# A change to a kernel

A Trainium2 kernel in Tile. Each change is traced through the code before it is run; then its result is given, and at the end why.

## The inputs

From the reference program:

~~~python
D_MODEL = 1024
BATCH = 1
SEQ = 1024
DEPTH = 1
RET_HEADS = 4
RET_DK = 256
RET_DV = 512
RET_CHUNK = 128
RET_QK_W = RET_HEADS * RET_DK
RET_V_W = RET_HEADS * RET_DV
ATT_GROUPS = ((128, 1), (512, 4), (2048, 16))
N_ATT_GROUPS = len(ATT_GROUPS)
ATT_HEADS_PER_GROUP = 4
ATT_HEAD_DIM = 128
ATT_GROUP_W = ATT_HEADS_PER_GROUP * ATT_HEAD_DIM
N_ATT_HEADS = N_ATT_GROUPS * ATT_HEADS_PER_GROUP
REL_BUCKETS = 32
REL_MAX_DIST = 2048
D_FF = 4 * D_MODEL
N_BRANCHES = 2
RMS_EPS = 1e-6
GN_EPS = 1e-5
ROPE_BASE = 10000.0
IN_SIZES = ([RET_QK_W, RET_QK_W, RET_V_W, RET_V_W]
            + [ATT_GROUP_W] * (3 * N_ATT_GROUPS)
            + [D_MODEL] * N_BRANCHES)
IN_COLS = sum(IN_SIZES)
IN_OFFSETS = [sum(IN_SIZES[:i + 1]) for i in range(len(IN_SIZES) - 1)]
kernel_name = "hybrid_retention_dilated_attn_block"
_drawn_inputs = setup_inputs
def setup_inputs(seed: int = 0) -> dict:
    key = jax.random.key(seed)
    ks = jax.random.split(key, 18)
    nrm = jax.random.normal
    f32 = jnp.float32
    return {
        "x": nrm(ks[0], (BATCH, SEQ, D_MODEL), f32),
        "c": nrm(ks[1], (BATCH, D_MODEL), f32),
        "w_ada": nrm(ks[2], (DEPTH, D_MODEL, 6 * D_MODEL), f32) * D_MODEL ** -0.5,
        "b_ada": nrm(ks[3], (DEPTH, 6 * D_MODEL), f32) * 0.02,
        "norm1_g": 1.0 + 0.02 * nrm(ks[4], (DEPTH, D_MODEL), f32),
        "w_in": nrm(ks[5], (DEPTH, D_MODEL, IN_COLS), f32) * D_MODEL ** -0.5,
        "rel_bias": nrm(ks[6], (REL_BUCKETS, N_ATT_HEADS), f32) * 0.5,
        "ret_gn_g": 1.0 + 0.02 * nrm(ks[7], (DEPTH, RET_V_W), f32),
        "ret_gn_b": 0.02 * nrm(ks[8], (DEPTH, RET_V_W), f32),
        "w_ret_out": nrm(ks[9], (DEPTH, RET_V_W, D_MODEL), f32) * RET_V_W ** -0.5,
        "w_att_out": nrm(ks[10], (DEPTH, ATT_GROUP_W, D_MODEL), f32) * ATT_GROUP_W ** -0.5,
        "w_o": nrm(ks[11], (DEPTH, D_MODEL, D_MODEL), f32) * D_MODEL ** -0.5,
        "norm2_g": 1.0 + 0.02 * nrm(ks[12], (DEPTH, D_MODEL), f32),
        "w_ff1": nrm(ks[13], (DEPTH, D_MODEL, D_FF), f32) * D_MODEL ** -0.5,
        "w_ff2": nrm(ks[14], (DEPTH, D_FF, D_MODEL), f32) * D_FF ** -0.5,
        "norm_f_g": 1.0 + 0.02 * nrm(ks[15], (D_MODEL,), f32),
    }
def setup_inputs(seed=0):
    import zlib
    import numpy as np
    out = dict(_drawn_inputs(seed))
    spreads = {}
    factors = {'norm1_g': 5.291,
     'ret_gn_g': 21.418,
     'ret_gn_b': 21.525,
     'norm2_g': 13.749,
     'norm_f_g': 21.063,
     'rel_bias': 14.762}
    for name, (base, spread) in spreads.items():
        noise = np.random.default_rng([zlib.crc32(name.encode()), seed]).standard_normal(out[name].shape)
        drawn = base * np.exp(spread * noise) if base else spread * noise
        out[name] = __import__('jax').numpy.asarray(drawn.astype(out[name].dtype))
    for name, factor in factors.items():
        out[name] = (out[name] * factor).astype(out[name].dtype)
    return out
~~~

## The kernel

This version passes the check below. Parts that the changes do not touch are left out, as marked.

~~~python
import itertools
import math
from contextlib import ExitStack
import numpy as np
import concourse.bass as bass
import concourse.tile as tile
from concourse import mybir
from concourse._compat import with_exitstack
F32 = mybir.dt.float32
F32R = mybir.dt.float32r
AF = mybir.ActivationFunctionType
ALU = mybir.AluOpType
# ... lines 13 to 111 left out
def block_kernel(ctx, tc, io, stop=None, dbg=None):
# ... lines 113 to 168 left out
    ORDER = ("11", "s1", "s3", "s2", "12", "22", "s4")
# ... lines 170 to 235 left out
        def run(self, items, sums, before=lambda q, n: None, after=lambda q, n: None, ahead=lambda q, n: False,
                rate=lambda q: 9, between=lambda q, n: None):
# ... lines 238 to 758 left out
    def u_place(i, part, j):
        name = f"uw{part}{i}{j}"
        return whl.tile([P, 1024], F32R, tag="w" + part, name=name) if i % 2 == 0 else x4(name, F32R)
    def u_block(i, blk, j):
        s, b = USEQ[i][0], ("11", "12", "21", "22").index(blk)
# ... lines 764 to 853 left out
    def more_values(ahead):
# ... lines 855 to 872 left out
        def pair_load(q):
            for part in (1, 2):
                a_load(q, part)
# ... lines 876 to 894 left out
        for i in range(len(USEQ)):
# ... lines 896 to 912 left out
            for p in range(4):
# ... lines 914 to 923 left out
                if i == last:
                    BA.prep((0, ORDER[p]))
# ... lines 926 to 956 left out
                t = x4(f"xa{name}{m}", F32R)
                XA[name, m] = t[:, :512], t[:, 512:]
            hi, lo = XA[name, m]
            nc.scalar.copy(hi, r)
            late_low(lambda lo=lo, r=r, hi=hi: nc.vector.tensor_sub(lo, r, fv(hi)))
    r_pairs = [("r", t, h) for h in range(H) for t in "qk"]
    a_pairs = [("a", g, p) for p in range(2) for g in range(3)]
    g_pairs = [("g", i) for i in range(len(GATES) // 2)]
    k_pairs = [("k", 2, p) for p in range(2)]
    s_pairs = [("s", i) for i in range(H * 3 // 4)]
    PAIRS = [{"r": r_pairs, "a": a_pairs, "g": g_pairs, "k": k_pairs, "s": s_pairs}[i].pop(0)
             for i in "rargrarkrargrarkgagasss"]
    MOD0 = 16 * len(ORDER) + 4
    NA = len(PAIRS)
    OA = {}
    def a_load(q, part):
        pair = PAIRS[q]
        src = io[{"g": "w_gate2", "a": "w_aq", "k": "w_ak2", "s": "w_rg2"}.get(pair[0]) or f"w_r{pair[1]}"]
        i = 2 * pair[1] + pair[2] if pair[0] == "a" else pair[-1]
        if q == 0 or q % 2 == 0 and part == 2:
            r = x4(f"wa{q}{part}")
        else:
            r = wraw.tile([P, 1024], F32, tag="raw", name=f"wa{q}{part}")
        nc.sync.dma_start(r, src[2 * i + part - 1])
        BA.raw[q, part] = r
    def a_place(kind, name):
        return x4(name, F32R) if kind == "x" else whl.tile([P, 1024], F32R, tag=kind, name=name)
    def a_two(name):
        t = x4(name)
        return t.rearrange("p (a b) -> p a b", a=2)
    pairs = {}
    def a_temps(name, i):
        if i == 0:
            pairs[name] = a_two(name)
        return pairs[name][:, i]
    def a_out(q, n, x, y=None):
        pair = PAIRS[q]
        if q not in OA:
            OA[q] = [x4(f"qa{q}{i}") for i in range(2)]
        i, t = int(n[0]) - 1, int(n[1]) - 1
        o, view = OA[q][i][:, 512 * t:512 * t + 512], lambda z: z
        if pair[0] in "ak" and pair[1] == 1:
            o = OA[q][i].rearrange("p (r n i) -> p r n i", r=4, n=2)[:, :, t, :]
            view = lambda z: z.rearrange("p (i r) -> p r i", r=4)
        elif pair[0] in "ak" and pair[1] == 2:
            o = OA[q][i].rearrange("p (r i) -> p r i", r=8)[:, :, 64 * t:64 * t + 64]
            view = lambda z: z.rearrange("p (i r) -> p r i", r=8)
        f = {"g": AF.Sigmoid, "s": AF.Silu}.get(pair[0], AF.Copy)
        if y is None:
            nc.scalar.activation(o, view(x), f)
        else:
            (nc.vector.tensor_add if n == "12" else nc.vector.tensor_sub)(o, view(x), view(y))
            if pair[0] in "gs":
                nc.scalar.activation(o, o, f)
        if n in ("12", "21"):
            if pair[0] == "g":
                dst = gate_d[GATES[2 * pair[1] + i]]
            elif pair[0] == "a":
                dst = aq_d[pair[2], pair[1], i]
            elif pair[0] == "k":
                dst = ak_d[pair[2], i]
            elif pair[0] == "s":
                dst = srg_d[2 * pair[1] + i]
            else:
                return
            nc.sync.dma_start(dst, OA[q][i])
    def rotate(q):
        _, t, h = PAIRS[q]
        u, v = BA.t[q]
        for hf in range(2):
            hs = slice(512 * hf, 512 * hf + 512)
            x1, x2, cos, sin = OA[q][0][:, hs], OA[q][1][:, hs], cs[:, 0, hs], cs[:, 1, hs]
            for f, o, x, y in ((nc.vector.tensor_mul, u, x2, sin), (nc.vector.tensor_mul, v, x1, sin),
                               (nc.vector.tensor_mul, x1, x1, cos), (nc.vector.tensor_mul, x2, x2, cos),
                               (nc.vector.tensor_sub, x1, x1, u), (nc.vector.tensor_add, x2, x2, v)):
                f(o, x, y)
                yield
        for i in range(2):
            nc.sync.dma_start(qk_d[h][:, 2 * (t == "k") + i], OA[q][i])
    gate_d = [dram.tile([P, S], F32, name=f"gated{i}") for i in range(16)]
# ... lines 1037 to 1044 stand in the diff
            t = cs[:, i % 2]
            if i > 1:
                m = G1 + i - 2
                nc.vector.scalar_tensor_tensor(t, t, 1.0, cb, op0=ALU.mult, op1=ALU.mult, accum_out=mods[:, m:m + 1])
            if i < NV:
                nc.sync.dma_start(t, io["w_ada"][G1 + i])
            if i == NV + 1:
                m = mods[:, G1:G1 + NV]
                nc.vector.tensor_add(m, m, vec[:, VC_BADA + G1:VC_BADA + G1 + NV])
    def queries_keys(ahead):
        for _ in range(4):
            copy_block()
        sums = [(q, n) for q in range(NA) for n in ORDER][4:]
        def before(q, n):
            if n == ORDER[0] and q + 2 < NA:
                for part in (1, 2):
                    a_load(q + 2, part)
        turns = []
        def after(q, n):
            if q == 0 and n == "22":
                gn_signs()
            if q == 3 and n == "22":
                nc.sync.dma_start(decay, io["decay"])
            if n in ("s1", "s2", "12"):
                copy_block()
            if turns:
                next(turns[0], None) or None
            if n == ORDER[-1] and PAIRS[q][0] == "r":
# ... lines 1073 to 1079 stand in the diff
            if q == NA - 1 and n == "12":
                v_base_load(0)
            if q == NA - 1 and n in ("12", "22"):
                v_w(0, int(n == "22"))
                v_low(0, int(n == "22"))
        BA.run([(q, n) for q in range(NA) for n in ORDER], sums, before, after, lambda q, n: n == "s2", lambda q: 1 if q == 0 else 2)
        while turns:
            drain(turns.pop())
        values(ahead)
    VPLAN = {"11": ("11", 1, "a"), "12": ("21", 1, "b"), "s1": ("t1", 1, "c"), "s2": ("t2", -1, "a"),
             "s3": ("t3", -1, "a"), "22": ("t4", -1, "a"), "s4": ("22", 1, "c")}
    VSEQ = [(hp, n) for hp in range(2) for n in VPLAN if n not in ("11", "12")]
    V = {"post": []}
    def v_place(i, part, j):
        name = f"vw{part}{i}{j}"
        return whl.tile([P, 1024], F32R, tag="w" + part, name=name) if i % 3 == 1 else x4(name, F32R)
    def v_load(i):
        hp, n = VSEQ[i]
        for j in range(2):
            lo = V["w", i, j] = v_place(i, "l", j)
            nc.sync.dma_start(fv(lo), wv_d[n][2 * hp + j])
    def v_w(i, j):
        lo, hi, sign = V["w", i, j], v_place(i, "h", j), float(VPLAN[VSEQ[i][1]][1])
        nc.scalar.activation(hi, fv(lo), AF.Copy, scale=sign)
        V["w", i, j] = hi, lo
        V["low", i, j] = lo, hi, sign
    def v_low(i, j):
        lo, hi, sign = V.pop(("low", i, j))
        if sign > 0:
            nc.vector.tensor_sub(lo, fv(lo), fv(hi))
        else:
            nc.vector.scalar_tensor_tensor(lo, fv(lo), -1.0, fv(hi), op0=ALU.mult, op1=ALU.subtract)
    def v_mm(i, p):
        hp, n = VSEQ[i]
        x, _, bank = VPLAN[n]
        new = n == "s1"
        if new:
            V["ps", bank, p] = ps_s(f"v{bank}{hp}{p}")
        for m in range(4):
            xh, xl = (t[:, p * P:p * P + P] for t in XA[x, m])
            wh, wl = (t[:, 512 * (m % 2):512 * (m % 2) + 512] for t in V["w", i, m // 2])
            mm3([V["ps", bank, p]], (xh, xl), [(wh, wl)], new and m == 0, m == 3, True)
    def v_post(i, p):
        hp, n = VSEQ[i]
        ps = V["ps", VPLAN[n][2], p]
        if n == "s1":
            V["r", p] = x4(f"vr{hp}{p}", F32R)
        r1, r2 = (fv(V["r", p])[:, 512 * j:512 * j + 512] for j in range(2))
        if n == "s2":
            nc.scalar.copy(r1, ps)
            return
        if n == "s1":
            nc.scalar.mul(r2, ps, -1.0)
            return
        t = V["r", p].rearrange("p (a b) -> p a b", a=2)
        if n != "s4" and i > len(VSEQ) - 4:
            t = x4(f"vo{i}{p}", F32R).rearrange("p (a b) -> p a b", a=2)
        elif n != "s4":
            t = wraw.tile([P, 2, DV], F32R, tag="raw", name=f"vo{i}{p}")
        if n == "22":
            nc.scalar.mul(t[:, 0], ps, -1.0)
            nc.vector.scalar_tensor_tensor(t[:, 1], ps, -1.0, fv(t[:, 0]), op0=ALU.mult, op1=ALU.subtract)
        else:
            src, dst = {"s3": (r2, r2), "s4": (r1, r2)}[n]
            (nc.vector.tensor_sub if n == "s3" else nc.vector.tensor_add)(dst, src, ps)
            nc.scalar.copy(t[:, 0], dst)
            nc.vector.tensor_sub(t[:, 1], dst, fv(t[:, 0]))
        blk = {"s4": "12", "s3": "22", "22": "21"}[n]
        nc.sync.dma_start(v_d[2 * hp + int(blk[0]) - 1][:, p + 4 * (int(blk[1]) - 1)], fv(t))
    def v_base(hp, p):
        V["ps", "a", p] = ps_s(f"va{hp}{p}")
        nc.scalar.copy(V["ps", "a", p], V["m", hp, p // 2][:, 512 * (p % 2):512 * (p % 2) + 512])
    def v_base_load(hp):
        for j in range(2):
            V["m", hp, j] = t = x4(f"vm{hp}{j}")
            nc.sync.dma_start(t.rearrange("p (a b) -> p a b", a=2), m11_d[hp][:, 2 * j:2 * j + 2])
    def values(ahead):
        last = len(VSEQ) - 1
        for i, (hp, n) in enumerate(VSEQ):
            if i + 2 <= last:
                v_load(i + 2)
            for p in range(4):
                v_mm(i, p)
                if V["post"]:
                    v_post(*V["post"].pop())
                V["post"].append((i, p))
                if i == 3 and p == 0:
                    v_base_load(1)
                if n == "s1" and p > 0:
                    v_base(hp, p - 1)
                if n == "s2" and p == 0:
                    v_base(hp, 3)
                if p < 2 and i < last:
                    v_w(i + 1, p)
                    if p:
                        v_low(i + 1, 0)
# ... lines 1176 to 1182 stand in the diff
                    first["release"]()
                if i == last - 1 and p in (1, 2):
                    jit_qk(p - 1)
                if i == last - 1 and p == 3:
                    ahead(2)
                if i == last and p == 0:
                    for m in range(4):
                        nc.gpsimd.dma_start(hh[2 * m][:, 512:], h12_d[m][:, 0])
                        nc.gpsimd.dma_start(hl[2 * m][:, 512:], h12_d[m][:, 1])
        v_post(*V["post"].pop())
        open_ret()
        chunk_tiles()
        for g in (1, 2):
            fetch(g)
        for i in range(2):
            R["s", i] = [R["p"].tile([P, 2, DV], F32R, name=f"state{n}{i}") for n in "hl"]
        R["state"] = R["p"].tile([P, 2, DV], F32, name="state")
        banks(False, True)
        hd["sT0"] = ps_s("sT00")
    steps.add(first_values, manual=True)
    steps.add(more_values, manual=True)
    steps.add(queries_keys, manual=True)
    RGW, n = [], 0
    for g in range(NG):
        RGW += [g - (g > 1)] * (n < 8 * len(RGW) + 1 <= n + RG[g // NC][g % NC])
        n += RG[g // NC][g % NC]
    for h in range(H):
        for c in range(NC):
            steps.add((lambda h, c: lambda ahead, *w: chunk(h, c, ahead, *w))(h, c),
                      ([wsplit(io["w_rg"][RGW.index(NC * h + c)])] if NC * h + c in RGW else []),
                      manual=True)
    A = {}
    att_ctx = ExitStack()
    right_ctx = ExitStack()
    def open_att():
        ret_ctx.close()
        r0.close()
        A["r1"] = right_ctx.enter_context(tc.tile_pool(name="right1", bufs=1, side="right", reuse_waits="tile"))
        A["p"] = att_ctx.enter_context(tc.tile_pool(name="att", bufs=1, reuse_waits="tile"))
    def ring(name, dt=F32R):
        return A["p"].tile([P, 1024], dt, tag="ring", bufs=8, name=name)
    GW = (1920, 1536, 1024)
    def pslice(g, t, blk):
        if g == 0:
            return (t[:, 0:128], 1) if blk == 0 else (t[:, 128 + 256 * (blk - 1):128 + 256 * blk], 2)
        if g == 1:
            r, n = blk // 2, blk % 2
            return (t[:, 384 * r:384 * r + 128], 1) if n == 0 else (t[:, 384 * r + 128:384 * r + 384], 2)
        return t[:, 128 * blk:128 * (blk + 1)], 1
    def tok(g, blk):
        return slice(128 * blk, 128 * blk + 128)
    def keys(g, blk):
        if g == 0 and blk > 0 or g == 1 and blk % 2 == 1:
            return slice(128 * (blk - 1), 128 * (blk + 1))
        return tok(g, blk)
    def by_blocks(ps, g):
        v = flat(ps)
        if g == 1:
            return v.rearrange("p (n i r) -> p r n i", n=2, r=4)
        if g == 2:
            return v.rearrange("p (i r) -> p r i", r=8)
        return v
    def shaped(t, g):
        if g == 1:
            return t.rearrange("p (r n i) -> p r n i", r=4, n=2)
        if g == 2:
            return t.rearrange("p (r i) -> p r i", r=8)
        return t
    SB = {
        0: [[1, 2], [3, 4], [5, 6], [7, 0]],
        1: [[1, 3], [5, 7], [0, 2, 4, 6]],
        2: [[0, 1, 2, 3], [4, 5, 6, 7]],
    }
    def bias_load(pair):
        bt = A["p"].tile([P, 1280], F32, tag="bias", name=f"bias{pair}")
        A["bias"] = bt
        for g in range(3):
            for a in range(2):
                src = bias_d[g][2 * pair + a]
                if g < 2:
# ... lines 1263 to 1717 left out
    def r_x_load(i):
        n, c = RSEQ[i]
        b = RPLAN[n][0]
        for m in range(4):
            h = 2 * c + m // 2
            src = y_d[h][:, YB.index(b)] if b in YB else yt_d[b][h]
# ... lines 1724 to 1752 left out
    def r_place(i, part, s):
        name = f"rw{part}{i}{s}"
        if i == 0:
            return G["p"].tile([P, 1024], F32R, tag="g0", bufs=8, name=name)
        if i % 3 == 1:
            return whl.tile([P, 1024], F32R, tag="w" + part, name=name)
# ... lines 1759 to 1938 left out
    def w1_load(q, part):
        if q < 2:
            t = G["p"].tile([P, 1024], F32, tag="g1", bufs=8, name=f"w1r{q}{part}")
        elif q < 3 or (q, part) == (3, 1):
            t = wraw.tile([P, 1024], F32, tag="raw", name=f"w1r{q}{part}")
        else:
            t = G["p"].tile([P, 1024], F32, tag="g0", bufs=8, name=f"w1r{q}{part}")
        nc.sync.dma_start(t, io["w_ff1"][2 * q + part - 1])
        BF.raw[q, part] = t
# ... lines 1948 to 1977 left out
    def a_sums(q, part):
        e, o = M["out", q]
        r = A["r1"].tile([P, 2, 512], F32, tag="att", bufs=8, name=f"as{q}{part}")
        if part == 0:
# ... lines 1982 to 1988 left out
        nc.sync.dma_start(xs_d[q // 4][:, 3 + 2 * part:5 + 2 * part, q % 4], r)
# ... lines 1990 to 2004 left out
    def ff1(ahead):
# ... lines 2006 to 2089 left out
        for q, part in ((3, 2), (4, 1), (4, 2)):
            w1_load(q, part)
# ... lines 2092 to 2096 left out
        sums += [(q, n) for q in range(4, NQ) for n in ORDER if (q, n) != (4, "11")]
        items = [(q, n) for n in ("s4", "22") for q in range(2)] + sums
        def before(q, n):
            if q > 2 and n == ("s1" if q < 5 else "11") and q + 2 < NQ:
                for part in (1, 2):
                    w1_load(q + 2, part)
# ... lines 2103 to 2107 left out
        late.update({(q + 1, n): (q, part) for q in range(4, 4 * NS) for part, n in enumerate(("11", "s1"))})
# ... lines 2109 to 2123 left out
        BF.run(items, sums[:], before, after, lambda q, n: n == "s2" or n == "22" and q < 2,
               lambda q: 2 if q > 3 and next(place) % len(ORDER) == 5 else 1, between)
# ... lines 2126 to 2140 left out
    def b_raw(c, b, s):
# ... lines 2142 to 2144 left out
        nc.sync.dma_start(t, io["w_ff2s"][(4 * c + ("11", "12", "21", "22").index(b)) * 2 + s])
# ... lines 2146 to 2469 left out
~~~

## The check

Each version is built for the chip and then run in the instruction-level simulator with its race detector on. The run must end, and the outputs must be finite and agree with the reference within bounds. A version can fail by a data race, a semaphore race, a deadlock, NaN or inf, wrong values, a read of memory that it has not written, or a refusal by the build. The simulator fills memory that was never written with NaN and refuses most reads of bytes that still belong to an earlier tile. Tile gives a tile its slot at its first write; tiles of one tag take their slots in the order in which the code first writes them, while other ready work may be reordered; a deadlock over slots is found when the kernel is built.

## Change 1, to the kernel above

~~~diff
--- before.py
+++ after.py
@@ -1037,8 +1037,8 @@
     BA = Blocks("qa", XA, ["x"] * 4 + ["wh", "wl"] * 3, lambda kind: True, a_place, a_two, a_temps, a_out)
     NV = 32
     turn = {"n": 0, "i": 0}
-    def mod_turn():
-        turn["n"] += 1
+    def mod_turn(part=1):
+        turn["n"] += part
         while turn["i"] < NV + 2 and 4 * turn["n"] > 7 * turn["i"]:
             i = turn["i"]
             turn["i"] += 1
@@ -1073,7 +1073,7 @@
                 while turns:
                     drain(turns.pop())
                 turns.append(rotate(q))
-            if q * len(ORDER) + ORDER.index(n) >= MOD0:
+            if q * len(ORDER) + ORDER.index(n) >= MOD0 and q < NA - 1:
                 mod_turn()
             if q == NA - 1 and n in ("s1", "s4"):
                 v_load(n == "s4")
@@ -1176,7 +1176,7 @@
                 if p == 2 and i < last:
                     v_low(i + 1, 1)
                 if i > 1:
-                    mod_turn()
+                    mod_turn(0.75)
                 if i == last - 2 and p == 2:
                     fetch(0)
                 if i == last - 2 and p == 3:
~~~

### Trace

1. The hunks in order.
 - `mod_turn(part=1)` with `turn["n"] += part`: changes the counter that meters the `w_ada` loads into `cs[:, i % 2]` and the VectorE dot products with `cb` into `mods`.
 - `and q < NA - 1`: drops the `mod_turn()` calls of the last pair in `queries_keys`.
 - `mod_turn(0.75)`: slows the calls inside `values`. No shape, tag, bank or explicit semaphore changes.

2. Is a fractional counter legal? `turn["n"]` appears only in `4 * turn["n"] > 7 * turn["i"]`. The indices come from `turn["i"] += 1`, which stays an integer. 0.75 is exact in binary, so there is no rounding. This closes.

3. Calls in `queries_keys`. `"rargrarkrargrarkgagasss"` has 23 letters, so NA = 23. `ORDER` has 7 entries and MOD0 = 16*7+4 = 116. Before, positions 116 to 160 gave 45 calls. Now q = 22 (positions 154 to 160) is excluded, leaving 38. The first call is still at q = 16, "12".

4. Does the start of the loads still follow the rotations? The last "r" in PAIRS is q = 14. Its `rotate` reads cs and is advanced by later `after` calls. The start is unmoved, so this relation is unchanged. Tile orders the DMA write after recorded reads of `cs`.

5. Calls in `values`. VPLAN without "11" and "12" has 5 names, so VSEQ has 10 entries and last = 9. `if i > 1` gives 8*4 = 32 calls. The total was 45+32 = 77 and is now 38 + 32*0.75 = 62.

6. Do all turns run? The last turn is i = NV+1 = 33, needing 4n > 231, or n > 57.75. Since 62 > 57.75 it runs, and `tensor_add(m, m, vec...)` is reached. Suspicion of missing `mods` columns closes by 248 > 231.

7. Order inside a turn. Turn i multiplies the `cs[:, i % 2]` loaded by turn i-2, into column G1+i-2, then loads row G1+i. Turn 0 and 1 only load, turn 31 loads last, and turns 32 and 33 only multiply. The while loop keeps that sequence at any rate, so values stay correct as long as all turns run and `cs` and `cb` are alive.

8. When do the last turns run now? After call k of `values`, n = 38 + 0.75k.
 - Turn 31 needs n > 54.25: k = 22, n = 54.5, at i = 7, p = 1.
 - Turn 32 needs n > 56: k = 24 gives exactly 56, not greater; k = 25 gives 56.75, at i = 8, p = 0.
 - Turn 33 needs n > 57.75: k = 26 gives 57.5; k = 27 gives 58.25, at i = 8, p = 2.
 Before the change, n = 45+k passed 57.75 at k = 13, which is i = 5, p = 0.

9. What lies between? `if i == last - 2 and p == 3:` runs `first["release"]()` at i = 7, p = 3, after that trip's `mod_turn`. Before, every turn was traced 11 calls before the release. Now turns 32 and 33 are traced after it. They issue `scalar_tensor_tensor(t, t, 1.0, cb, ...)`, which reads and writes both halves of `cs` and reads `cb`.

10. Does that release cover `cs` or `cb`? The body of `first["release"]` and the allocation of `cs` and `cb` are in left-out lines. Printed evidence narrows it. `x4` and the XA tiles remain in use at i = 8 and 9 (`v_place`, `v_mm`, and `vo` through `x4` for i > 6), so they are not what goes. `wraw` is used much later by `w1_load`. `cs` is the rotary table, then the staging buffer for these turns, and its printed use formerly ended at i = 5. It fits an early-phase pool let go just before `jit_qk`. This is an inference, not a printed line.

11. If it is covered, what follows? At i = 8, p = 1, `jit_qk(0)` is traced right after the release and may be the first user of the freed bytes. Turn 33 at i = 8, p = 2 would read `cs[:, 1]` and `cb` after that. Turn 32 at i = 8, p = 0 also follows the release. No DMA write to `cs` follows the release, since turn 31 is the last load.

12. Consumers of `mods`: the sum finishes at i = 8, p = 2. The next printed step is `ahead(2)` at p = 3, then the chunks. No printed line reads `mods[:, G1:...]` earlier. Operands remain fp32 and no tile is added, so space is unchanged.

13. Weighing. The count completes and the arithmetic holds. A changed relation is that turns 32 and 33 now fall past `first["release"]()`. If that release holds `cs` or `cb`, the suspected fault lies in the reads of turns 32 and 33. If it does not, nothing else printed breaks. The placement of the release makes the fault somewhat more likely than not.

Verdict before the run: it reads memory that it has not written, or goes out of bounds (chance of passing: 42 in 100).

### Result

The version passed the check. It also gave the right result on a Trainium2 chip.

## Why change 1 passed

A near version read memory that it had not written, or went out of bounds:

~~~text
RuntimeError: Attempt to read data for sbuf tensor mods_73 (id: 8) accessed memory that's partially uninitialized
~~~

From that version to this one:

~~~diff
--- before.py
+++ after.py
@@ -1177,5 +1177,5 @@
                     v_low(i + 1, 1)
                 if i > 1:
-                    mod_turn(0.6)
+                    mod_turn(0.75)
                 if i == last - 2 and p == 2:
                     fetch(0)
~~~

The place most easily broken is the total credit that drives the turns. The rule comes from the code: the loop runs turn i only while `4 * turn["n"] > 7 * turn["i"]`, so turn 33 (`i == NV + 1`) needs `turn["n"]` above 57.75. `queries_keys` makes 38 calls (positions 116 to 153), and `values` makes 32 (i = 2 to 9, four each).

With `mod_turn(0.75)` the total is 38 + 24 = 62, so turn 33 runs, at the 27th call in `values` (i = 8, p = 2). It writes column G1+31 through `accum_out` and adds the bias to all 32 columns.

With `mod_turn(0.6)` the total is 38 + 19.2 = 57.2. Turn 32 needs more than 56 and runs, but turn 33 does not. Column G1+31 is never written and `tensor_add(m, m, vec...)` is skipped. That fits the message that `mods_73` is "partially uninitialized"; the reading instruction is not named, so the later reader of that column is only likely.

The turns that fall after `first["release"]()` did no harm in the simulator, and the chip run gave the right result. The body of that release is left out, so what it does stays unshown.

The trace in hindsight. Steps 10 and 13 went wrong. Step 11 is conditional on the release covering `cs` or `cb`, and its call positions are right. Step 10 proposed that `first["release"]()` frees `cs` or `cb` because "It fits an early-phase pool let go just before `jit_qk`". It had called that an inference, yet step 13 weighed it as "somewhat more likely than not" with no further evidence. No printed line ties `cs` or `cb` to that release, and the passing run shows that the reads of turns 32 and 33 met no lost bytes. The printed lines do not disprove the suspicion either, so an open question should have lowered confidence without turning the forecast to a failure.

The calculation that mattered was in steps 5 and 6: 62 against the 57.75 threshold. It held on recount, as did the call positions in step 8 and the 11 calls in step 9. Step 12 made a small slip: after the `mod_turn` of i = 8, p = 2 the next printed step is `jit_qk(1)` in the same trip, and `ahead(2)` comes only at p = 3. The trace did not spell out how small a factor would fail: anything at or below 19.75/32, about 0.617, leaves turn 33 out, assuming no calls in left-out lines. The passing kernel before the change had 77 and so ample margin.

To carry over. When a change slows a counter that meters out work and nothing drains the remainder, sum all credits and compare them with the threshold of the last turn. Give a suspicion about an unprinted release less weight than that count.
